# A change to a kernel

A Trainium2 kernel in Tile for eight cores. Each change is traced through the code before it is run; then its result is given, and at the end why.

## The inputs

From the reference program:

~~~python
D_MODEL = 1024
BATCH = 1
SEQ = 128
DEPTH = 2
DEC_BATCH = 1
DEC_SEQ = 512
PAST_LEN = 128
GRID_W = 64
HEAD_DIM = 64
N_HEADS = 8
N_KV_HEADS = 2
GROUP = N_HEADS // N_KV_HEADS
ATTN_W = N_HEADS * HEAD_DIM
KV_W = N_KV_HEADS * HEAD_DIM
WINDOW = 128
BLOCK = 128
HY_W = 512
FILT_EMB = 33
FILT_BANDS = (FILT_EMB - 1) // 2
FILT_HIDDEN = 64
D_FF = 2816
CONV_W = 3
ROPE_BASE = 10000.0
LN_EPS = 1e-5
DEEPNORM_ALPHA = (2 * DEPTH) ** 0.25
DEEPNORM_BETA = (8 * DEPTH) ** -0.25
IN_COLS = ATTN_W + 2 * KV_W + 3 * HY_W + 2 * D_MODEL
SPLITS = [ATTN_W, ATTN_W + KV_W, ATTN_W + 2 * KV_W, ATTN_W + 2 * KV_W + 3 * HY_W,
          ATTN_W + 2 * KV_W + 3 * HY_W + D_MODEL]
kernel_name = 'hybrid_dit_swa_hyena_deepnorm_step'
~~~

The reference program's inputs, by name, type and shape, before any split over the cores:

~~~text
x_prompt: bfloat16 [1, 128, 1024]
x_sample: bfloat16 [1, 512, 1024]
cache_k: bfloat16 [1, 2, 128, 2, 64]
cache_v: bfloat16 [1, 2, 128, 2, 64]
c: bfloat16 [1, 1024]
c_ctx: bfloat16 [1024]
w_ada: bfloat16 [2, 1024, 6144]
b_ada: bfloat16 [2, 6144]
w_in: bfloat16 [2, 1024, 4352]
attn_sink: bfloat16 [2, 8]
hy_conv_w: bfloat16 [2, 3, 1536]
hy_conv_b: bfloat16 [2, 1536]
filt_w1: bfloat16 [2, 33, 64]
filt_b1: bfloat16 [2, 64]
filt_freq1: bfloat16 [2, 64]
filt_w2: bfloat16 [2, 64, 64]
filt_b2: bfloat16 [2, 64]
filt_freq2: bfloat16 [2, 64]
filt_w3: bfloat16 [2, 64, 1024]
hy_bias: bfloat16 [2, 512]
w_pa: bfloat16 [2, 512, 1024]
w_pb: bfloat16 [2, 512, 1024]
w_out: bfloat16 [2, 1024, 1024]
ln1_g: bfloat16 [2, 1024]
ln1_b: bfloat16 [2, 1024]
w_up: bfloat16 [2, 1024, 5632]
ffn_conv_w: bfloat16 [2, 3, 2816]
ffn_conv_b: bfloat16 [2, 2816]
w_down: bfloat16 [2, 2816, 1024]
ln2_g: bfloat16 [2, 1024]
ln2_b: bfloat16 [2, 1024]
~~~

## The kernel

This version passes the check below. Parts that the changes do not touch are left out, as marked.

~~~python
import math
import numpy as np
import concourse.bass as bass
from concourse import mybir
BF = mybir.dt.bfloat16
F32 = mybir.dt.float32
I32 = mybir.dt.int32
AF = mybir.ActivationFunctionType
OP = mybir.AluOpType
AX = mybir.AxisListType
import ml_dtypes
BF_NP = ml_dtypes.bfloat16
# ... lines 13 to 113 left out
def kernel(tc, ins, outs):
# ... lines 115 to 124 left out
    with es:
# ... lines 126 to 552 left out
        def ip_mm(l, ci, j, B):
            c0, c1 = DCH[ci]
            n = c1 - c0
            src = e1[l][ci]
            W = win_t[l]
            ps = psum("mm")
            for k in range(8):
                i = mm_(ps[:, :n], W[:, k, j * 128:(j + 1) * 128], src[:, k, 0:n], start=k == 0, stop=k == 7)
                marks.setdefault(("in", l), i)
                if j == 3:
                    marks.setdefault(("gate", l), i)
            ipp[ci, j] = ps
        def ip_ev(l, ci, j, B):
# ... lines 566 to 617 left out
        def ip(l, ci, j, B):
            ip_mm(l, ci, j, B)
            ip_ev(l, ci, j, B)
# ... lines 621 to 636 left out
        def conv(l, B, c0, c1):
            n = c1 - c0
            t = cwt[l]
            p1 = psum("mm")
            p2 = psum("mm")
            for s0, s1, w in segs(c0, c1):
                a = zc(s0)
                m = s1 - s0
                for r in range(3):
                    mm_(p1[:, s0 - c0:s1 - c0], t[:, r, :], zb1[:, a + r - 1:a + r - 1 + m], start=r == 0, stop=r == 2)
                for r in range(3):
                    mm_(p2[0:64, s0 - c0:s1 - c0], t[0:64, 3 + r, 0:64], zb2[:, a + r - 1:a + r - 1 + m], start=r == 0, stop=r == 2)
            S.activation(B["xx"][:, c0:c1], p1[:, :n], AF.Identity, bias=vcol(3, l))
            V.scalar_tensor_tensor(out=B["uv"][0:64, c0:c1], in0=p2[0:64, :n], scalar=vcol(7, l, 0, 64), in1=B["xx"][0:64, c0:c1],
                                   op0=OP.add, op1=OP.mult)
# ... lines 652 to 720 left out
        def att_soft(l, st):
            nb = len(st)
            sm = P2.tile([128, 6, 4], F32, name="asm", tag="asm", bufs=4)
            for i, (b, ps, w, vs, _) in enumerate(st):
                V.tensor_reduce(out=sm[:, 0, i:i + 1], in_=ps[:, :w], axis=AX.X, op=OP.max)
                V.tensor_scalar(out=sm[:, 1, i:i + 1], in0=sm[:, 0, i:i + 1], scalar1=-0.125, scalar2=sinkf[:, l:l + 1], op0=OP.mult, op1=OP.min)
            for i, (b, ps, w, vs, _) in enumerate(st):
                k = b
                if b < 0:
                    e = P2.tile([128, 384], BF, name="ae", tag="ge")
                else:
                    e = P2.tile([128, 512], BF, name="ae", tag="h") if k == 3 else P1.tile([128, 512], BF, name="ae", tag=f"val{k}")
                S.activation(e[:, :w], ps[:, :w], AF.Exp, scale=0.125, bias=sm[:, 1, i:i + 1], accum_out=sm[:, 2, i:i + 1])
                st[i][4] = e
            S.activation(sm[:, 3, 0:nb], sm[:, 1, 0:nb], AF.Exp, bias=sinkp[:, l:l + 1])
            return sm
# ... lines 737 to 757 left out
        def att_po(l, B, st, pts):
            po = psum("at")
            for i, (b, ps, w, vs, e) in enumerate(st):
                nk = w // 128
                for t in range(nk):
                    x = mm_(po[0:64, i * 128:(i + 1) * 128], vs[t], pts[i][:, t * 128:(t + 1) * 128], start=t == 0, stop=t == nk - 1)
            o = 128 + st[0][0] * 128
            V.tensor_copy(B["ah"][0:64, o:o + len(st) * 128], po[0:64, 0:len(st) * 128])
# ... lines 766 to 835 left out
        def up_mm(l, B, ci, i, which=(0, 1)):
# ... lines 837 to 933 left out
                V.scalar_tensor_tensor(out=fin["yb"][:, s0:s1], in0=ps[:, s0 - c0:s1 - c0], scalar=modv[1][:, 5, w:w + 1],
                                       in1=B["ax2"][:, s0:s1], op0=OP.mult, op1=OP.add)
            S.activation(fin["sq"][:, c0:c1], fin["yb"][:, c0:c1], AF.Square)
            m = len(FT[ci])
            tp = psum("mm", BF, 1024)
            for i, q in enumerate(FT[ci]):
                nc.tensor.transpose(tp[:, i * 128:(i + 1) * 128], fin["yb"][:, q * 128:(q + 1) * 128], ident[:])
            ot = P2.tile([128, 4, 128], BF, name="ot", tag="ot", bufs=1)
            V.tensor_copy(ot[:, 0:m, :], tp[:, :m * 128].rearrange("p (a b) -> p a b", b=128))
            fin["ot"] = ot
        def fin_send(ci):
            gather(fin["eo"][ci], fin["ot"][:, 0:len(FT[ci]), :], "R p i d -> S p i R d")
        def fin_stats(ci):
            m = len(FT[ci])
            ps = psum("at")
            for i, q in enumerate(FT[ci]):
                mm_(ps[:, i:i + 1], fin["yb"][:, q * 128:(q + 1) * 128], onesd[:], start=True, stop=True)
                mm_(ps[:, m + i:m + i + 1], fin["sq"][:, q * 128:(q + 1) * 128], onesd[:], start=True, stop=True)
            st = P2.tile([128, 10], F32, name="st", tag="st")
            S.copy(st[:, 0:2 * m], ps[:, 0:2 * m])
            gather(est[1][ci][:, :, 0:2 * m], st[:, 0:2 * m])
        def fin_apply(ci, sc, i, aff, eng):
            t = fin["t"]
            q = FT[ci][i]
            o = fin["o"][:, q, :]
            y = fin["eo"][ci][:, i].rearrange("p r d -> p (r d)")
            if aff is S:
                S.activation(o, y, AF.Identity, scale=sc[:, 4, i:i + 1], bias=sc[:, 5, i:i + 1])
            else:
                V.tensor_scalar(out=o, in0=y, scalar1=sc[:, 4, i:i + 1], scalar2=sc[:, 5, i:i + 1], op0=OP.mult, op1=OP.add)
            eng.tensor_tensor(out=o, in0=o, in1=t[:, 0, :], op=OP.mult)
            eng.tensor_tensor(out=o, in0=o, in1=t[:, 1, :], op=OP.add)
        def fin_out(q):
            dst = outs[0][0] if q == 0 else outs[1][0, (q - 1) * 128:q * 128, :]
            nc.sync.dma_start(out=dst, in_=fin["o"][:, q, :])
        def bufs_for(l, ax_t):
            B = {}
            B["kq"] = P1.tile([128, 640], BF, name="kq", tag="kq")
            B["q"] = P1.tile([64, 640], BF, name="q", tag="q")
            B["k"] = P1.tile([64, 640], BF, name="k", tag="k")
            B["uv"] = P1.tile([128, 640], BF, name="uv", tag="uv")
            B["uvT"] = P1.tile([128, 5, 128], BF, name="uvT", tag="uvT")
            B["xx"] = P1.tile([128, 640], BF, name="xx", tag="xx")
            B["g"] = P1.tile([128, 2, 640], BF, name="g", tag="g")
            B["ah"] = P1.tile([128, 640], BF, name="ah", tag="ah")
            B["mg"] = P1.tile([128, 640], BF, name="mg", tag="kq")
            B["fo"] = P1.tile([128, 640], BF, name="fo", tag="kq")
            B["h2"] = P2.tile([128, 640], BF, name="h2", tag="h")
            B["hn"] = P2.tile([128, 640], BF, name="hn", tag="h")
            B["u2"] = P1.tile([128, 3, 640], BF, name="u2", tag="u2")
            B["val"] = [P1.tile([128, 640], BF, name=f"val{i}", tag=f"val{i}") for i in range(3)]
            B["yb"] = P1.tile([128, 640], BF, name="yb", tag="uv")
            B["yb2"] = P1.tile([128, 640], BF, name="yb2", tag="xx")
            B["ax"] = ax_t
            B["ax2"] = P2.tile([128, 640], F32, name="ax2", tag="ax")
            if l == 0:
                B["axn"] = P2.tile([128, 640], F32, name="axn", tag="ax")
            return B
        def warm(n):
            ps = psum("at")
            for i in range(n):
                mm_(ps[:], ident[:], cst["dft"][:, 0, 0, :], start=True, stop=True)
        def front3(l, B, h, sp, gl=((0, 3), (0, 4), (1, 3), (1, 4))):
            gi = list(gl)
            gate = []
            def g_mm():
                a = gi.pop(0)
                ip_mm(l, a[0], a[1], B)
                gate.append(a)
            def g_ev():
                while gate:
                    a = gate.pop(0)
                    ip_ev(l, a[0], a[1], B)
            hy_dft(l, B, False)
            hy_dft(l, B, True)
            mp = att_soft(l, sp)
            s01 = att_scores(l, B, [0, 1])
            m01 = att_soft(l, s01)
            s23 = att_scores(l, B, [2, 3])
            dp = att_norm(sp, mp)
# ... lines 1014 to 1040 stand in the diff
            ffn_diags(l)
        def back(l, B, h):
            run = lambda k: h[k]() if k in h else None
            run("o")
            kv_prep(l, B)
            pj = proj(l, B, 0)
            proj_ev(l, B, 0, *pj)
            pj = proj(l, B, 1)
            proj_ev(l, B, 1, *pj)
            run("p")
            corr(l, 1, layer_w[l]["up"], 704)
            run("e")
            out_prep(l, B)
            q0 = out_mm(l, B, 0)
            q1 = out_mm(l, B, 1)
            warm(3)
            ln_stats(B["yb"], [q0, q1], est[0][0])
            out_send(l, B, 1)
            run("a")
            warm(5 if l else 2)
            sc = ln_chain(5, est[0][0])
            table(AF.Gelu)
            up_mm(l, B, 0, 0)
            run("c")
            rw = ln_rows(sc, UCH)
            up_mm(l, B, 0, 1, (0,))
            ln_rows2(rw)
            run("k")
            up_mm(l, B, 0, 1, (1,))
            up_e1(l, B, 0, 0)
            up_mm(l, B, 0, 2, (0,))
            up_e1(l, B, 0, 1)
            up_e2(l, B, 0, 0)
            up_mm(l, B, 0, 2, (1,))
            up_e2(l, B, 0, 1)
            up_e1(l, B, 0, 2)
            up_e3(l, B, 0, 0)
            up_mm(l, B, 1, 0)
            up_e2(l, B, 0, 2)
            run("m")
            up_e3(l, B, 0, 1)
            up_e1(l, B, 1, 0)
            up_mm(l, B, 1, 1)
            up_e3(l, B, 0, 2)
            up_e2(l, B, 1, 0)
            up_e1(l, B, 1, 1)
            up_e3(l, B, 1, 0)
            out_fin(l, B, 0)
            out_fin(l, B, 1)
            up_mm(l, B, 1, 2)
            up_e2(l, B, 1, 1)
            out_fin2(l, B, 0)
            up_e1(l, B, 1, 2)
            up_e3(l, B, 1, 1)
            down(l, B, 0, (0,))
            up_e2(l, B, 1, 2)
            up_e3(l, B, 1, 2)
            out_fin2(l, B, 1)
            table(AF.Exp)
            kv_out(l, B)
            run("n")
            down(l, B, 0, (1, 2))
            if l == 0:
                post_mm(l, B, 0)
            run("d")
            down(l, B, 1, (0,))
            if l:
                fin_mm(B, 0)
                fin_send(0)
            down(l, B, 1, (1,))
            if l:
                fin_stats(0)
            down(l, B, 1, (2,))
        with tc.collective(replica_groups=ALL, sems=24,
                           shared_outs=[t[:] for t in e1[0] + e1[1] + ex + e3 + e4 + eu[0] + [ekv]] + [t[:] for a in est for t in a] + [t[:] for t in eab.values()]) as cc:
            cc_box[0] = cc
            cc_box[1] = list(cc.sems)
            gather(e1[0][0][:, :, 0:383], h_sb[:, 0:383])
            loads_after(hmod)
            load_win_c(0, win_t[0], ((128, pid * 64 + 1280), (192, pid * 64 + 768)))
            load_filt(0)
            load_filt(1)
            load_win_c(0, win_t[0], ((0, kvh * 64 + 512), (64, pid * 64)))
            load_const("win", [128, 5, 128], tabs["win"][bass.ds(pid * 128, 128), :].rearrange("p (a b) -> p a b", b=128), F32)
            load_const("rot", [128, 128], tabs["rot"][:, :])
            load_const("cos", [128, 512], tabs["cos"][:, :])
            load_const("sin", [128, 512], tabs["sin"][:, :])
            load_const("dft", [128, 2, 4, 512], tabs["dft"][:, :, :, :])
            ctx0 = load_ctx(0)
            load_const("dftp", [128, 4, 128], tabs["dftp"][:, :, :])
            load_const("mask", [128, 256], tabs["mask"][:, :])
            load_ada(0, 3)
            load_ada(0, 4)
            load_win_b(0, win_t[0])
            load_const("idft", [128, 2, 4, 512], tabs["idft"][:, :, :, :])
            load_const("sel", [4, 2, 128], tabs["sel"][:, :, :])
            pab0 = load_pab(0)
            load_ada(0, 2)
            up0 = load_up(0)
            vec_filt()
            filt_prep(0)
            filt_prep(1)
            filt_mlp(0, 0)
            filt_mlp(1, 0)
            vec_a()
            B0 = bufs_for(0, ax)
            conv_diags(0)
            gather(e1[0][1][:], h_sb[:, 383:640])
            vectors_b()
            filt_prep2(0)
            filt_prep2(1)
            ip(0, 0, 2, B0)
            ip(0, 0, 1, B0)
            filt_mlp(0, 1)
# ... lines 1155 to 1169 stand in the diff
            def f0c():
                vec_b()
                ada_chunk(0, 3)
                ada_chunk(0, 4)
                ada_chunk(0, 2)
                affine(0, 1, 0, 4, 3)
            def f0p():
                loads_after(marks["proj0"])
                load_up2(0, up0)
                filt_w3(1)
            front3(0, B0, {"c": f0c}, sp0)
            def f0k():
                loads_after(marks["up", 0])
                load_ada(0, 5)
                load_ada(1, 1)
                layer_w[0]["dn"] = load_dn(0)
                load_ada(1, 0)
                win_t[1] = load_win_a(1)
                load_win_r(1, win_t[1])
                load_win_b(1, win_t[1])
                box.append(load_ctx(1))
                load_ada(1, 3)
                load_ada(1, 4)
            def f0a():
                ada_chunk(0, 5)
            def f0m():
                ada_chunk(1, 1)
                ada_chunk(1, 0)
                affine(0, 2, 1, 1, 0)
            def f0l():
                conv_diags(1)
            box = []
            back(0, B0, {"p": f0p, "k": f0a, "m": f0m, "c": f0k, "d": f0l, "a": lambda: filt_dft(1)})
            ctx1 = box[0]
            B1 = bufs_for(1, B0["axn"])
            post_mm(0, B0, 1)
            corr(0, 2, win_t[1], 640, (0,))
            post_st(0, B0)
            post_hn(0, B0, 1)
            late = []
            corr(0, 2, win_t[1], 640, (1,), late)
            sc = ln_chain(5, est[1][0])
            ip_mm(1, 0, 2, B1)
            rw = ln_rows(sc, DCH)
            for o, i_ in late:
                V.tensor_copy(o, i_)
            ip_mm(1, 0, 1, B1)
            ln_rows2(rw)
            loads_after(marks["chain"])
            layer_w[1] = {}
            layer_w[1]["pab"] = load_pab(1)
            load_ada(1, 2)
            layer_w[1]["up"] = load_up(1)
            layer_w[1]["dn"] = load_dn(1)
            ip_ev(1, 0, 2, B1)
            ip_ev(1, 0, 1, B1)
            ip_mm(1, 0, 0, B1)
            ip_mm(1, 1, 2, B1)
            ip_ev(1, 0, 0, B1)
            ip_mm(1, 1, 1, B1)
            conv(1, B1, 0, 382)
            ip_ev(1, 1, 2, B1)
            ip_ev(1, 1, 1, B1)
            ip_mm(1, 1, 0, B1)
            uv_trans(1, B1, 0, 2)
            layer_w[1]["ctx"] = ctx_fin(1, ctx1)
            conv(1, B1, 382, 640)
            ip_ev(1, 1, 0, B1)
            uv_trans(1, B1, 2, 5)
            sp1 = att_scores(1, B1, [-1])
            def f1c():
                ada_chunk(1, 3)
                ada_chunk(1, 4)
                ada_chunk(1, 2)
                affine(1, 1, 1, 4, 3)
            def f1p():
                post_fin(0, B0, 0)
                post_fin(0, B0, 1)
            def f1e():
                post_fin2(0, B0, 0)
                post_fin2(0, B0, 1)
# ... lines 1251 to 1274 left out
~~~

## The check

Each version is built for the chip and then run in the instruction-level simulator with its race detector on. The run must end, and the outputs must be finite and agree with the reference within bounds. A version can fail by a data race, a semaphore race, a deadlock, NaN or inf, wrong values, a read of memory that it has not written, or a refusal by the build. The simulator fills memory that was never written with NaN and refuses most reads of bytes that still belong to an earlier tile. Tile gives a tile its slot at its first write; tiles of one tag take their slots in the order in which the code first writes them, while other ready work may be reordered; a deadlock over slots is found when the kernel is built.

## Change 1, to the kernel above

~~~diff
--- before.py
+++ after.py
@@ -1014,27 +1014,28 @@
             pp = att_pt(sp, dp)
             hy_prod(l, B, False)
             g_mm()
-            m23 = att_soft(l, s23)
             d01 = att_norm(s01, m01)
             p01 = att_pt(s01, d01, True)
             hy_prod(l, B, True)
-            g_mm()
+            g_ev()
+            m23 = att_soft(l, s23)
             att_po(l, B, sp, pp)
+            att_po(l, B, s01, p01)
             hy_idft_mm(l, B, False)
             hy_idft_mm(l, B, True)
-            g_ev()
-            att_po(l, B, s01, p01)
+            g_mm()
             hy_out(l, B, 0, 128)
             hy_out(l, B, 128, 384)
             gather(e2[0][:], B["ah"][:, 0:384])
             hy_out(l, B, 384, 640)
             d23 = att_norm(s23, m23)
-            g_mm()
             p23 = att_pt(s23, d23)
             g_ev()
             g_mm()
             att_po(l, B, s23, p23)
             gather(e2[1], B["ah"][:, 384:640])
+            g_ev()
+            g_mm()
             g_ev()
             if "c" in h:
                 h["c"]()
@@ -1155,15 +1156,15 @@
             ip(0, 1, 2, B0)
             filt_mlp(1, 1)
             ip(0, 1, 1, B0)
-            ip_mm(0, 0, 0, B0)
             conv(0, B0, 0, 382)
-            ip_mm(0, 1, 0, B0)
+            conv(0, B0, 382, 640)
             filt_w3(0)
             table(AF.Exp)
-            conv(0, B0, 382, 640)
-            ip_ev(0, 0, 0, B0)
+            ip_mm(0, 0, 0, B0)
+            ip_mm(0, 1, 0, B0)
             uv_trans(0, B0, 0, 5)
             layer_w[0] = {"ctx": ctx_fin(0, ctx0), "pab": pab0, "up": up0}
+            ip_ev(0, 0, 0, B0)
             ip_ev(0, 1, 0, B0)
             sp0 = att_scores(0, B0, [-1])
             filt_dft(0)
~~~

### Trace

1. Hunks in order.
 - front3, first part: `m23 = att_soft(l, s23)` moves below `hy_prod(l, B, True)`. The second `g_mm()` becomes a `g_ev()`. `att_po(l, B, s01, p01)` moves ahead of both `hy_idft_mm` calls, and a `g_mm()` follows them. This touches tags asm, val2 and h, `psum("at")`, `psum("mm")` and B["g"].
 - front3, tail: one `g_mm()` before `p23` goes, and a `g_ev()`, `g_mm()` pair appears after the second e2 gather.
 - Layer-0 prologue: both convs run back to back. `ip_mm(0,0,0)` and `ip_mm(0,1,0)` follow `table(AF.Exp)`, and `ip_ev(0,0,0)` moves after `ctx_fin`.

2. Does the gate list still match? `gl` holds (0,3), (0,4), (1,3), (1,4).
 - New order: mm(0,3), ev, mm(0,4) after the iDFT, ev after `p23`, mm(1,3), ev after the gather, mm(1,4), ev.
 - That is four pops of four entries, each evacuated once, with `gate` empty before `h["c"]`. `gi.pop(0)` never meets an empty list.
 - `marks.setdefault(("gate", l), i)` is still set by the first matmul of (0,3), at the same place.

3. PSUM for the gates: the old code held (0,3) and (0,4) together across both `hy_idft_mm` calls. The new code holds at most one gate tile at a time. The bank count of "mm" is not printed, but this demand falls.

4. Could `hy_out` read a gate column that is now written later? (0,4) is now evacuated after all three `hy_out` calls, where it used to precede them. In the old code `hy_out(l, B, 384, 640)` ran before the evacuation of (1,3) and (1,4), so that call cannot depend on chunk-1 gates. The same function serves the lower columns, so a gate read there is not supported by the printed lines. The consumers of B["g"] lie beyond the last `g_ev()`, in `back`.

5. Does delaying `m23` starve `p01`? The s23 score banks now stay held through `att_norm(s01, m01)` and `att_pt(s01, d01, True)`.
 - `att_pt(sp, dp)` already ran in that condition, after `s23 = att_scores(...)` and before `m23`.
 - By `p01`, the readers of the sp and s01 scores (`V.tensor_reduce` and the Exp) come earlier in the code, so those banks can be released.
 - As data, the s23 reads need only scores already computed, not `p01`.
 - The bodies of `att_scores` and `att_pt` are left out; no cycle appears in the printed lines.

6. SBUF tags in `att_soft`: "asm" has bufs=4 and three tiles are made per front, in order sp, s01, s23 as before. The e tiles are ge for -1, val0 and val1 for blocks 0 and 1, val2 and h for 2 and 3. Moving s23 later leaves its val2 and h tiles written before `att_pt(s23, d23)`. If a `p01` tile shared one of these tags (unseen), its reader `att_po(l, B, s01, p01)` needs nothing from s23.

7. Writes to B["ah"]: for sp, `o = 128 + (-1)*128 = 0`, so columns 0:128; for s01, o=128 and columns 128:384; for s23, o=384 and columns 384:640. All on partitions 0:64. The first gather of 0:384 still follows the two `att_po` and two `hy_out` calls, and the second follows `att_po(s23)` and `hy_out(384,640)`. Gather order is e2[0], e2[1] as before, so collective semaphores keep their sequence.

8. Prologue conv: `conv(0, B0, 382, 640)` reads zb1 and zb2. Both `ip(0,1,2)` and `ip(0,1,1)` precede it. Does it need j=0? The old second conv preceded both j=0 evacuations. Layer 1 likewise runs `conv(1, B1, 382, 640)` before `ip_ev(1, 1, 0, B1)`. Closed.

9. `uv_trans(0, B0, 0, 5)` and `ctx_fin` now precede `ip_ev(0,0,0)`. Could they read its output? The old order already ran all five blocks and `ctx_fin` before `ip_ev(0,1,0)`, so chunk 1's j=0 is not an input. `ctx_fin(0, ctx0)` receives no B. `att_scores(0, B0, [-1])`, which needs q and k, stays after both evacuations.

10. "mm" pressure there: the old code kept (0,0) and (0,1) j=0 tiles live while conv took p1 and p2. The new code keeps the same two live across `uv_trans` and `ctx_fin`, whose PSUM use is unseen. Convs now hold only their own pair. Any tile these helpers take has evacuation independent of the j=0 tiles. Matmuls reach separate tiles with `start=k == 0`, which per the Trainium skill's PSUM page clears the bits of that bank only.

11. Weighing: no new operand, shape or DMA appears. The riskiest access is the longer hold on s23 scores while `p01` is transposed; the earlier `att_pt(sp, dp)` under the same hold answers it as far as printed. A slot deadlock is the residual risk. The forecast is a pass.

Verdict before the run: it passes the check (chance of passing: 84 in 100).

### Result

The version passed the check.

## Why change 1 passed

A near version read memory that it had not written, or went out of bounds:

~~~text
concourse.bass_interp.WorkerFailure: Worker process crashed during simulation: 1 (exit code 1), 2 (exit code 1), 3 (exit code 1), 4 (exit code 1), 6 (exit code 1), 8 (exit code 1)
Worker 1 raised RuntimeError: Attempt to read data for sbuf tensor g_366 (id: 101) accessed memory that's partially uninitialized
(The other workers' errors are in this exception's `raised`, and on stderr.)
~~~

From that version to this one:

~~~diff
--- before.py
+++ after.py
@@ -1036,4 +1036,6 @@
             gather(e2[1], B["ah"][:, 384:640])
             g_ev()
+            g_mm()
+            g_ev()
             if "c" in h:
                 h["c"]()
~~~

The easiest break was the count of gate projections. `gl` lists four entries, (0, 3), (0, 4), (1, 3), (1, 4). Each `g_mm()` pops exactly one with `gi.pop(0)`, and `g_ev()` evacuates only what was popped, so four `g_mm()` calls are needed and one `g_ev()` must follow the last.

The change removes the `g_mm()` that followed `hy_prod(l, B, True)` and the one before `p23`. It puts one back after the two `hy_idft_mm` calls. With the two untouched calls, after `hy_prod(l, B, False)` and before `att_po(l, B, s23, p23)`, that makes three. The pair `g_mm()`, `g_ev()` after `gather(e2[1], B["ah"][:, 384:640])` supplies the fourth, for (1, 4).

The near version lacks only that pair. There (1, 4) stays in `gi`, no matmul or evacuation runs for it, and nothing objects, since a leftover list entry raises no error. Its run stopped on a read of `sbuf tensor g_366` that was "partially uninitialized". That is likely `B["g"]`, the tile named "g", with the (1, 4) part unwritten; the reading instruction is not named. The rule, that a version can fail by a read of memory that it has not written, comes from the check and the message. The count comes from the code.

The conv and `att_soft` moves keep their producers ahead of them in the printed lines. The pass settles nothing about the chip.

The trace in hindsight. The forecast was right. Step 2 decided it: "four pops of four entries, each evacuated once" recounts correctly, and the near version, with three pops, shows what a miscount does. Step 11 ranked the longer hold on the s23 scores as the riskiest place, whereas the run of the near version points to the gate count. Steps 5, 6 and 10 rested on left-out bodies (`att_scores`, `att_pt`, `uv_trans`, `ctx_fin`), and steps 4 and 9 inferred what `hy_out`, `uv_trans` and `ctx_fin` read from the old order. The result settles those doubts for the build and the simulator: no slot deadlock, and no read of unwritten gate or j=0 data.

To carry over. When calls that each pop one item of a work list are moved about, recount the calls against the list's length and check that an evacuation follows the last one, because a leftover item raises no error until its unwritten output is read.
